# A change to a kernel

A Trainium2 kernel in raw Bass. Each change is traced through the code before it is run; then its result is given, and at the end why.

## The inputs

From the reference program:

~~~python
D_MODEL = 1024
BATCH = 1
SEQ = 2048
DEPTH = 1
DEC_BATCH = 8
DEC_SEQ = 8
PAST_LEN = 16384
PAGE_SIZE = 128
CONV_WIDTH = D_MODEL // 2
CONV_KERNEL = 31
HEAD_DIM = 64
RWKV_WIDTH = D_MODEL
RWKV_HEADS = RWKV_WIDTH // HEAD_DIM
DECAY_RANK = 64
ICLR_RANK = 64
GATE_RANK = 128
GLU_COLS = 2 * CONV_WIDTH
RW_START = GLU_COLS
RW_COLS = 3 * RWKV_WIDTH + DECAY_RANK + ICLR_RANK + GATE_RANK
GATE_START = RW_START + RW_COLS
IN_COLS = GATE_START + 2 * D_MODEL
N_GROUPS = 4
EXPERTS_PER_GROUP = 8
N_EXPERTS = N_GROUPS * EXPERTS_PER_GROUP
TOP_K_IN_GROUP = 2
D_EXPERT = 256
MOE_BLOCK = 128
NORM_EPS = 1e-6
LN_EPS = 1e-5
GN_EPS = 64e-5
kernel_name = "hybrid_conformer_rwkv7_hiermoe_step"
~~~

The reference program's inputs, by name, type and shape:

~~~text
x_prompt: float32 [1, 2048, 1024]
x_sample: float32 [8, 8, 1024]
state_conv: float32 [1, 8, 30, 512]
state_shift: float32 [1, 8, 1024]
state_wkv: float32 [1, 8, 16, 64, 64]
norm1_g: float32 [1, 1024]
w_in: float32 [1, 1024, 6400]
conv_dw_w: float32 [1, 31, 512]
conv_dw_b: float32 [1, 512]
conv_ln_g: float32 [1, 512]
conv_ln_b: float32 [1, 512]
conv_out_w: float32 [1, 512, 1024]
conv_out_b: float32 [1, 1024]
rwkv_mu: float32 [1, 3328]
rwkv_w0: float32 [1, 1024]
rwkv_w2: float32 [1, 64, 1024]
rwkv_a0: float32 [1, 1024]
rwkv_a2: float32 [1, 64, 1024]
rwkv_g2: float32 [1, 128, 1024]
rwkv_k_k: float32 [1, 1024]
rwkv_k_a: float32 [1, 1024]
rwkv_r_k: float32 [1, 16, 64]
rwkv_gn_g: float32 [1, 1024]
rwkv_gn_b: float32 [1, 1024]
rwkv_out_w: float32 [1, 1024, 1024]
w_o: float32 [1, 1024, 1024]
norm2_g: float32 [1, 1024]
router_group_w: float32 [1, 1024, 4]
router_group_b: float32 [1, 4]
router_expert_w: float32 [1, 1024, 32]
router_expert_b: float32 [1, 32]
expert_w_gate: float32 [1, 32, 1024, 256]
expert_w_up: float32 [1, 32, 1024, 256]
expert_w_down: float32 [1, 32, 256, 1024]
final_norm_g: float32 [1024]
~~~

## The kernel

This version passes the check below. Parts that the changes do not touch are left out, as marked.

~~~python
from contextlib import ExitStack
from math import exp
import concourse.bass as bass
from concourse import mybir
P = 128
D = 1024
KC = D // P
NP = 2048
DB, DS = 8, 8
NS = DB * DS
T = NP + NS
TC = T + DB
CW = D // 2
CB = CW // P
CK = 31
HIST = CK - 1
HD = 64
NPAIR = D // P
C = 64
NCH = T // C
RWB = 26
Q, QW = 5, TC // 5
SEG, SW = 6, T // 6
NG, NE, EPG = 4, 32, 8
# ... lines 25 to 27 left out
NT = (T + P - 1) // P
# ... lines 29 to 35 left out
ds = bass.ds
# ... lines 37 to 41 left out
        self.w_down, self.ident, self.masks, self.doubling, self.eye, self.seq = (ins[n] for n in ("w_down", "ident", "masks", "doubling", "eye", "seq"))
        self.state_s, self.norm_f, self.earlier = (ins[n] for n in ("state_s", "norm_f", "earlier"))
# ... lines 44 to 54 left out
    def sb(self, name, shape, dt=F32):
        return self.ctx.enter_context(self.nc.sbuf_tensor(f"{self.name}_{name}", shape, dt))
    def psum(self, name, shape, dt=F32):
        return self.ctx.enter_context(self.nc.psum_tensor(f"{self.name}_{name}", shape, dt))
    def sem(self, name):
        self.sems.append(self.ctx.enter_context(self.nc.semaphore(f"{self.name}_{name}")))
        return self.sems[-1]
# ... lines 62 to 129 left out
def project_block(pe, bank, w, u, waits, bank_ready):
    for q in range(Q):
        waits(q)
        for kc in range(KC):
            mm = pe.matmul(bank[:, q, 0:QW], w[:, kc, :], u[:, kc, q * QW:(q + 1) * QW],
                           start=kc == 0, stop=kc == KC - 1)
        mm.then_inc(bank_ready, 1)
def project_glu(nc, g):
    with Phase(nc, "glu") as ph:
        w = ph.sb("w", [P, 2, KC, P])
        sig = ph.sb("sig", [P, TC])
        bank = ph.psum("bank", [P, Q, 512])
# ... lines 142 to 145 left out
        last = Q - 1
# ... lines 147 to 206 left out
        bank = ph.psum("bank", [P, Q, 512])
# ... lines 208 to 273 left out
        bank = ph.psum("bank", [P, Q, 512])
# ... lines 275 to 335 left out
def prepare_recurrence(nc, g):
    with Phase(nc, "prep") as ph:
# ... lines 338 to 340 left out
        rows = {n: ph.sb(n, [P, T]) for n in
# ... lines 342 to 351 left out
        consts_set, in_ready, keep_set, pp_ready, g_stored, alpha_stored, rho_stored, beta_stored, kappa_stored, bonus_stored = (
            ph.sem(n) for n in ("consts_set", "in_ready", "keep_set", "pp_ready", "g_stored", "alpha_stored", "rho_stored",
                                "beta_stored", "kappa_stored", "bonus_stored"))
        sq_ready, lw_ready, sum_ready, before_ready, kk0_ready, rn_ready, kk_ready, t1_ready, kp_ready, b_ready, \
            lam_ready, lam_before_ready, lam_inv_ready, alpha_ready, rho_ready, rk_ready, kappa_ready, beta_ready, \
            ends_ready, ln_ready = credit = [ph.sem(n) for n in (
# ... lines 358 to 360 left out
        lora_done, lora_read, head_done, head_read = (
            ph.sem(n) for n in ("lora_done", "lora_read", "head_done", "head_read"))
        seg = [slice(s * SW, (s + 1) * SW) for s in range(SEG)]
        stores = ((g_stored, 16), (alpha_stored, 16), (rho_stored, 16), (beta_stored, 16), (kappa_stored, 16), (bonus_stored, 16))
        with ph.block() as block:
# ... lines 366 to 384 left out
            def _(sp):
                for s, n in stores:
                    sp.sem_inc(s, n)
                with sp.Fori(0, NPAIR) as p:
                    def chunked(i):
                        return g.zc[:, :, i, ds(p, 1), :].rearrange("c p a t -> p c (a t)")
                    def row(x):
                        return x[:, :].rearrange("p (c t) -> p c t", t=C)
# ... lines 393 to 403 left out
            def _(pe):
# ... lines 405 to 408 left out
                with pe.Fori(0, NPAIR) as p:
                    pe.wait_ge(lora_loaded, p * 16 + 16)
                    for s in range(SEG):
                        pe.wait_ge(lora_read, p * SEG + (s + 1))
                        for j, x in enumerate((lora_in, lora_in, gate_in)):
                            mm = pe.matmul(lora_bank[:, j, s % 2, 0:SW], lora_w[:, j, :], x[:, seg[s]], start=True, stop=True)
                        mm.then_inc(lora_done, 1)
                    for h, (ready, x) in enumerate(((sq_ready, RK), (rk_ready, RK))):
# ... lines 417 to 421 left out
            def _(act):
# ... lines 423 to 426 left out
                act.activation(lora_in[0:C, :], lora_in[0:C, :], ACT.Tanh).then_inc(in_ready, 1)
                act.activation(gate_in[:, :], gate_in[:, :], ACT.Sigmoid).then_inc(in_ready, 1)
                act.wait_ge(par_loaded, 16)
                with act.Fori(0, NPAIR) as p:
                    def last(s):
# ... lines 432 to 436 left out
                    last(before_ready)
                    last(sum_ready)
                    act.wait_ge(beta_stored, p * 16 + 16)
                    act.wait_ge(g_stored, p * 16 + 16)
                    for s in range(SEG):
# ... lines 442 to 444 left out
                        act.copy(G[:, seg[s]], lora_bank[:, 2, s % 2, 0:SW]).then_inc(lora_read, 1)
# ... lines 446 to 456 left out
            def _(dve):
# ... lines 458 to 467 left out
                dve.memset(keep[:, 0:NP:C], 0.0)
                dve.memset(keep[:, NP:T:DS], 0.0).then_inc(keep_set, 1)
                dve.wait_ge(par_loaded, 16)
                dve.tensor_scalar(par[:, :, 4], par[:, :, 3], -1.0, 1.0, ALU.mult, ALU.add).then_inc(keep_set, 1)
                dve.wait_ge(keep_set, 3)
                with dve.Fori(0, NPAIR) as p:
# ... lines 474 to 487 left out
                    dve.tensor_tensor_scan(L[:, :], keep[:, :], W[:, :], 0.0, ALU.mult, ALU.add).then_inc(sum_ready, 1)
# ... lines 489 to 492 left out
                    dve.tensor_scalar(W[:, :], A[:, :], pp[:, 3:4], pp[:, 4:5], ALU.mult, ALU.add).then_inc(t1_ready, 1)
# ... lines 494 to 505 left out
                    dve.tensor_copy(g.lam_p[:, pd, :].rearrange("p a c -> p (a c)"), X2[:, C - 1:NP:C])
# ... lines 507 to 513 left out
                    dve.tensor_tensor(X3[:, :], X3[:, :], k[:, :], ALU.mult).then_inc(kappa_ready, 1)
                    dve.wait_ge(v_loaded, p * 16 + 16)
                    dve.wait_ge(bonus_stored, p * 16 + 16)
                    for s in range(SEG):
                        dve.wait_ge(head_done, p * (2 * SEG) + (SEG + s + 2))
                        dve.tensor_tensor(B[:, seg[s]], head_bank[:, s % 2, 0:SW], v[:, seg[s]], ALU.mult).then_inc(head_read, 1)
def recurrence(nc, g):
# ... lines 521 to 530 stand in the diff
        tt = ph.sb("tt", [P, NPAIR, C])
        zt = ph.sb("zt", [P, NPAIR, C])
        ws = ph.sb("ws", [P, NPAIR, HD])
        us = ph.sb("us", [P, NPAIR, HD])
        qt, rt, vt = (ph.sb(n, [P, 2, NPAIR, C]) for n in ("qt", "rt", "vt"))
        ys = ph.sb("ys", [P, 2, NPAIR, C])
        BD = [P, NPAIR, 2, C]
        beta_bd, kappa_bd, v_bd, a_bd, t_bd, u_bd, state_bd = single = [
            ph.sb(n, BD) for n in ("beta_bd", "kappa_bd", "v_bd", "a_bd", "t_bd", "u_bd", "state_bd")]
        alpha_bd, bt_bd, tt_bd, vt_bd, betat_bd, kappat_bd = double = [
            ph.sb(n, [P, 2] + BD[1:]) for n in ("alpha_bd", "bt_bd", "tt_bd", "vt_bd", "betat_bd", "kappat_bd")]
        bank = ph.psum("bank", [P, 8, NPAIR, C])
# ... lines 543 to 559 stand in the diff
        half = [slice(0, HD), slice(HD, P)]
        NPC = NCH - 1
        def spread(copy, dst, src):
            copy(dst[half[0], :, 0, :], src[half[0]])
            return copy(dst[half[1], :, 1, :], src[half[1]])
        def over_pairs(m, n=NPAIR):
            return m.unsqueeze(1).to_broadcast([m.shape[0], n, m.shape[1]])
        passed, dve_passed = ph.sem("passed"), ph.sem("dve_passed")
# ... lines 568 to 591 stand in the diff
                sp.wait_ge(bv_ready, NPAIR + 1)
                sp.dma_start(g.wkv_s, states_s[:, :, :, :]).then_inc(state_stored, 16)
                sp.wait_ge(state_stored, 32)
                sp.wait_ge(y_stored[0], 16 * (NPC // 2) + 32)
                sp.wait_ge(y_stored[1], 16 * (NPC // 2) + 16)
            @block.gpsimd
            def _(pool):
                for t in (*single, state):
                    pool.memset(t[:], 0.0)
                for t in double:
                    op = pool.memset(t[:], 0.0)
# ... lines 603 to 624 stand in the diff
                    pool.sem_inc(passed, 1)
                    spread(pool.tensor_copy, vt_bd[:, u], vt[:, u]).then_inc(vt_bd_ready, 1)
                def advance_u(c):
                    pool.wait_ge(u_ready, c + 2)
                    pool.wait_ge(y_done, c + 2)
                    pool.sem_inc(passed, 1)
                    spread(pool.tensor_copy, u_bd, us).then_inc(u_bd_ready, 1)
                def advance_state(c):
                    pool.wait_ge(state_ready, c + 2)
# ... lines 634 to 662 stand in the diff
                spread(pool.tensor_copy, beta_bd, z[:, 0, 1]).then_inc(expanded, 1)
# ... lines 664 to 759 stand in the diff
                    ahead(i * 2 + 2, 0, i * 2 + 1)
# ... lines 761 to 767 stand in the diff
                        pe.wait_ge(masked, n * NPAIR + a + 1)
# ... lines 769 to 819 stand in the diff
                    ahead(i * 2 + 2, 0, i * 2 + 1)
                ahead(NPC - 1, 1, NPC - 2)
                ahead(NPC, 0, NPC - 1)
                advance_y(NPC, 0)
# ... lines 824 to 858 stand in the diff
                def advance_u(c):
                    dve.wait_ge(u_done, c + 3)
# ... lines 861 to 868 stand in the diff
                def ahead(c, u, m=0, advance=None):
# ... lines 870 to 884 stand in the diff
                    ahead(i * 2 + 2, 0, 0, i * 2 + 1)
                ahead(NPC - 1, 1, 0, NPC - 2)
                ahead(NPC, 0, 1, NPC - 1)
                c = NPC
                by_seq = seq[:, :].unsqueeze(2).to_broadcast([P, DB, HD])
                dve.sem_inc(masked, 1)
                dve.sem_inc(cross_picked, 1)
                for n, out in enumerate((ws, read_s)):
                    for a in range(NPAIR):
# ... lines 894 to 896 left out
                        dve.tensor_tensor(picked[:, :, :], bank[:, W_BANK], by_seq, ALU.mult).then_inc(masked, 1)
                        dve.wait_ge(masked, k + 2)
                        dve.tensor_reduce(out[:, a, :], picked[:, :, :].rearrange("p b v -> p v b"), AX.X, ALU.add).then_inc(cross_picked, 1)
                dve.wait_ge(cross_picked, 2 * NPAIR + 1)
                dve.wait_ge(w_done, c + 3)
                dve.tensor_tensor(ws[:, :, :], bank[:, W_BANK], ws[:, :, :], ALU.add).then_inc(w_ready, 1)
                advance_u(c)
                dve.sem_inc(bv_ready, 1)
                dve.wait_ge(u_ready, c + 2)
                dve.wait_ge(y_done, c + 3)
                zf = z[:, 0].rearrange("p i a t -> p (i a t)")
                for a in range(NPAIR):
                    if a:
                        dve.wait_ge(s_done, NPC + 2 + a)
                    for j, x in enumerate((vt[:, 0, a, :], us[:, a, :])):
# ... lines 912 to 919 stand in the diff
    with Phase(nc, "finish") as ph:
        buf = {n: ph.sb(n, [P, 2, T]) for n in ("y", "bonus", "gate")}
        sq = ph.sb("sq", [P, T])
        rstd = ph.sb("rstd", [P, T])
        heads = ph.sb("heads", [P, P])
        means = ph.sb("means", [P, P])
# ... lines 926 to 928 left out
        bank = ph.psum("bank", [P, SEG, 512])
        loaded = [ph.sem("loaded0"), ph.sem("loaded1")]
        par_loaded, consts_set, pp_ready, mean_done, centred, squared, var_done, ln_ready, rstd_ready, scaled, biased, \
            mixed_ready, conv_mean, conv_centred, conv_squared, conv_var, conv_ln, conv_rstd, conv_scaled, conv_sig, \
            conv_ready = (
                ph.sem(n) for n in (
# ... lines 935 to 939 left out
        with ph.block() as block:
            @block.sync
            def _(sp):
                sp.dma_start(par[:, :, :], g.norm_par).then_inc(par_loaded, 16)
                with sp.Fori(0, NPAIR // 2) as i:
                    for u in range(2):
                        sp.wait_ge(mixed_ready, i * 2 + (u + 1))
                        for x, src in ((y, g.y), (bonus, g.bonus), (gate, g.go)):
                            sp.dma_start(x[:, u], src[ds(i * 2 + u, 1)].rearrange("a p t -> p (a t)")).then_inc(loaded[u], 16)
            @block.tensor
            def _(pe):
                pe.wait_ge(consts_set, 5)
                with pe.Fori(0, NPAIR // 2) as i:
                    for u in range(2):
# ... lines 954 to 956 left out
                        for s in range(SEG):
                            mm = pe.matmul(bank[:, s, 0:SW], heads[:, :], y[:, u, seg[s]], start=True, stop=True)
                        mm.then_inc(mean_done, 1)
                        pe.wait_ge(squared, p + 1)
                        for s in range(SEG):
                            mm = pe.matmul(bank[:, s, 0:SW], heads[:, :], sq[:, seg[s]], start=True, stop=True)
                        mm.then_inc(var_done, 1)
                pe.wait_ge(ln_ready, NPAIR + 1)
                for s in range(SEG):
                    for b in range(CB):
                        mm = pe.matmul(bank[:, s, 0:SW], means[:, :], g.conv[:, b, seg[s]], start=b == 0, stop=b == CB - 1)
                mm.then_inc(conv_mean, 1)
# ... lines 969 to 1006 left out
            def _(dve):
# ... lines 1008 to 1017 left out
                with dve.Fori(0, NPAIR // 2) as i:
                    for u in range(2):
# ... lines 1020 to 1030 left out
                        dve.scalar_tensor_tensor(yu, yu, pp[:, 1:2], bonus[:, u], ALU.add, ALU.add).then_inc(biased, 1)
# ... lines 1032 to 1042 left out
                for b in range(CB):
                    dve.wait_ge(conv_sig, b + 1)
                    dve.scalar_tensor_tensor(g.conv[:, b, :], g.conv[:, b, :], par[:, 3, b:b + 1], sq[:, :],
                                             ALU.add, ALU.mult).then_inc(conv_ready, 1)
def mix_branches(nc, g):
    with Phase(nc, "branch") as ph:
# ... lines 1049 to 1054 left out
        bank = ph.psum("bank", [P, 2, 2, 512])
        w_loaded = [ph.sem("w_loaded0"), ph.sem("w_loaded1")]
        gate_loaded = [ph.sem("gate_loaded0"), ph.sem("gate_loaded1")]
        bias_loaded, bank_ready, bank_free, bb_ready, gated_ready, m_ready, m_free = (
            ph.sem(n) for n in ("bias_loaded", "bank_ready", "bank_free", "bb_ready", "gated_ready",
                                "m_ready", "m_free"))
        m_stored = ph.pool_dma_sem("m_stored")
        with ph.block() as block:
# ... lines 1063 to 1082 left out
            def _(pe):
                with pe.Fori(0, KC // 2) as i:
                    for u in range(2):
                        cb = i * 2 + u
                        pe.wait_ge(w_loaded[u], i * 16 + 16)
                        for q in range(Q):
# ... lines 1089 to 1091 left out
                            for src, b, k0, kn in ((g.mixed, 0, 0, KC), (g.conv, 1, KC, CB)):
                                for kc in range(kn):
                                    mm = pe.matmul(bank[:, b, (q + u) % 2, 0:n], w[:, u, k0 + kc, :], src[:, kc, q * QW:q * QW + n],
# ... lines 1095 to 1122 left out
def route(nc, g):
    with Phase(nc, "route") as ph:
# ... lines 1125 to 1128 left out
        ident = ph.sb("ident", [P, P])
# ... lines 1130 to 1159 left out
        padded, ends, starts, zeros = (ph.sb(n, [P, NE]) for n in ("padded", "ends", "starts", "zeros"))
# ... lines 1161 to 1166 left out
        bank = ph.psum("bank", [P, 8, 512])
# ... lines 1168 to 1180 left out
        passed = ph.sem("passed")
        with ph.block() as block:
            @block.sync
            def _(sp):
# ... lines 1185 to 1190 left out
                def load(t, u):
                    sp.wait_ge(x2_ready, t + 1)
                    sp.dma_start(m[:, u], g.m[:, :, ds(t * P, P)].rearrange("k p t -> p k t")).then_inc(m_loaded[u], 16)
                    sp.dma_start(x[:, u], g.x[ds(t * P, P)]).then_inc(x_loaded[u], 16)
                def store(t, u):
                    sp.wait_ge(x2_ready, t + 3)
                    sp.dma_start(g.x2[ds(t * P, P)], x2[:, u]).then_inc(x2_stored[u], 16)
                    sp.wait_ge(h_ready, t + 1)
                    sp.dma_start(g.h[ds(t * P, P)], h[:, u]).then_inc(h_stored[u], 16)
# ... lines 1200 to 1209 left out
            def _(pe):
                pe.wait_ge(consts_loaded, 16 * NCONST)
                pe.wait_ge(consts_set, 1)
                def tile(t, u):
                    pe.wait_ge(m_loaded[u], t * 8 + (16 - 8 * u))
                    pe.wait_ge(x2_ready, t + 2)
                    for n in range(2):
                        for kc in range(KC):
                            mm = pe.matmul(bank[:, n], m[:, u, kc, :], w_o[:, kc, n * 512:(n + 1) * 512], start=kc == 0, stop=kc == KC - 1)
# ... lines 1219 to 1221 left out
                    for kc in range(KC):
                        mm = pe.transpose(bank[:, 2 + kc // 4, (kc % 4) * P:(kc % 4 + 1) * P], h[:, u, kc * P:(kc + 1) * P], ident[:, :])
# ... lines 1224 to 1226 left out
                    for kc in range(KC):
                        mm = pe.matmul(bank[:, 4, 0:NG + NE], hT[:, kc, :], rw[:, kc, :], start=kc == 0, stop=kc == KC - 1)
# ... lines 1229 to 1378 left out
def run_experts(nc, g):
    DEPTH = 2
    HW = 2 * DE
# ... lines 1382 to 1384 left out
        ident = ph.sb("ident", [P, P])
        rows = ph.sb("rows", [P, DEPTH], I32)
# ... lines 1387 to 1393 left out
        bank = ph.psum("bank", [P, 8, 512])
# ... lines 1395 to 1401 left out
        passed = ph.sem("passed")
# ... lines 1403 to 1497 left out
        rows = ph.sb("rows", [P, 2, 2], I32)
# ... lines 1499 to 1507 left out
        passed = ph.sem("passed")
# ... lines 1509 to 1519 left out
                def load(t, u):
                    sp.wait_ge(out_ready, t + 1)
                    sp.dma_start(x2[:, u], g.x2[ds(t * P, P)]).then_inc(x2_loaded[u], 16)
                def store(t, u, n):
                    sp.wait_ge(out_ready, t + 3)
                    sp.dma_start(g.y_out[ds(t * P, n)], out[0:n, u]).then_inc(out_stored[u], 16)
# ... lines 1526 to 1584 left out
    g.zc = scratch("zc", [NCH, P, 4, NPAIR, C])
# ... lines 1586 to 1694 left out
~~~

## The check

Each version is built for the chip and then run in the instruction-level simulator with its race detector on. The run must end, and the outputs must be finite and agree with the reference within bounds. A version can fail by a data race, a semaphore race, a deadlock, NaN or inf, wrong values, a read of memory that it has not written, or a refusal by the build. The simulator fills memory that was never written with NaN and refuses most reads of bytes that still belong to an earlier tile. The race detector takes semaphore waits and drains, with what follows from them, as order. Queue order serves between TensorE's matmuls and transposes, except in the row-tile case below; on another engine it does not order a compute instruction's write after an earlier compute instruction's read, whatever the distance. It also counts as data races, when nothing orders them, two engines on one PSUM bank and 32-partition quadrant, reads included; two matmuls from different row tiles of one tiling mode into one bank and quadrant; and two Pool instructions in which different Q7 cores both read or both write the same 16 partitions, the cores being counted from each operand's start partition. A wait on an engine's compute instruction covers its earlier compute instructions. Most reads of SBUF or PSUM bytes last written under another tensor's name are refused, padding included.

## Change 1, to the kernel above

~~~diff
--- before.py
+++ after.py
@@ -521,10 +521,12 @@
     LEVELS = 5
     with Phase(nc, "wkv") as ph:
         z = ph.sb("z", [P, 2, 4, NPAIR, C])
+        rho = ph.sb("rho", [P, 2, NPAIR, C])
         v = ph.sb("v", [P, 2, NPAIR, C])
         masks = ph.sb("masks", [P, 2, 5, C])
         doubling = ph.sb("doubling", [P, LEVELS, C], I32)
         eye = ph.sb("eye", [P, C])
+        ident = ph.sb("ident", [P, P])
         seq = ph.sb("seq", [P, DB])
         state = ph.sb("state", [P, NPAIR, HD])
         grown = ph.sb("grown", [P, NPAIR, HD])
@@ -543,17 +545,19 @@
         states_s = ph.sb("states_s", [P, NPAIR, DB, HD])
         picked = ph.sb("picked", [P, DB, HD])
         read_s = ph.sb("read_s", [P, NPAIR, HD])
-        T_BANK, Z_BANK, X_BANK, B3, B4, W_BANK, Y_BANK, S_BANK = range(8)
+        T_BANK, Z_BANK, X_BANK, TURN_BANK, W_BANK, YS_BANK = 0, 2, 3, 4, 6, 7
         z_loaded, v_loaded = ([ph.sem(f"{n}_loaded{u}") for u in range(2)] for n in ("z", "v"))
         y_stored = [ph.sem("y_stored0"), ph.sem("y_stored1")]
+        rho_loaded = [ph.sem("rho_loaded0"), ph.sem("rho_loaded1")]
+        tt_bd_ready = [ph.sem("tt_bd_ready0"), ph.sem("tt_bd_ready1")]
         consts_loaded, state_stored, cleared, expanded, aq_done, br_done, a_done, vt_done, betat_done, kappat_done, \
             t_done, z_done, x_done, tt_ready, q_ready, br_ready, a_ready, vt_ready, betat_ready, kappat_ready, \
-            t_ready, z_ready, tt_bd_ready, vt_bd_ready, w_done, w_ready, u_done, u_ready, u_bd_ready, y_done, y_ready, \
+            t_ready, z_ready, vt_bd_ready, w_done, w_ready, u_done, u_ready, u_bd_ready, y_done, y_ready, \
             s_done, grown_ready, state_ready, state_bd_ready, cross_done, masked, cross_read, cross_picked, masked_tt, bv_ready = (
                 ph.sem(n) for n in (
                     "consts_loaded", "state_stored", "cleared", "expanded", "aq_done", "br_done", "a_done", "vt_done",
                     "betat_done", "kappat_done", "t_done", "z_done", "x_done", "tt_ready", "q_ready", "br_ready",
-                    "a_ready", "vt_ready", "betat_ready", "kappat_ready", "t_ready", "z_ready", "tt_bd_ready",
+                    "a_ready", "vt_ready", "betat_ready", "kappat_ready", "t_ready", "z_ready",
                     "vt_bd_ready", "w_done", "w_ready", "u_done", "u_ready", "u_bd_ready", "y_done", "y_ready",
                     "s_done", "grown_ready", "state_ready", "state_bd_ready", "cross_done", "masked", "cross_read",
                     "cross_picked", "masked_tt", "bv_ready"))
@@ -568,24 +572,36 @@
         with ph.block() as block:
             @block.sync
             def _(sp):
-                for dst, src in ((masks, g.masks), (doubling, g.doubling), (eye, g.eye), (seq, g.seq), (states_s, g.state_s)):
+                for dst, src in ((masks, g.masks), (doubling, g.doubling), (eye, g.eye), (seq, g.seq), (states_s, g.state_s), (ident, g.ident)):
                     sp.dma_start(dst[:], src).then_inc(consts_loaded, 16)
                 sp.sem_inc(y_stored[0], 16)
                 sp.sem_inc(y_stored[1], 16)
                 def load(c, u):
-                    sp.wait_ge(y_done, c + 1)
+                    sp.wait_ge(expanded, c + 1)
+                    sp.wait_ge(a_done, c + 1)
                     sp.dma_start(z[:, u].rearrange("p i a t -> p (i a t)"),
                                  g.zc[ds(c, 1)].rearrange("c p i a t -> p (c i a t)")).then_inc(z_loaded[u], 16)
                     sp.dma_start(v[:, u], g.xm[2 * NPAIR:3 * NPAIR, :, ds(c * C, C)].rearrange("a p t -> p a t")).then_inc(v_loaded[u], 16)
+                def load_rho(c, u):
+                    sp.wait_ge(y_done, c + 1)
+                    sp.dma_start(rho[:, u], g.zc[ds(c, 1), :, 1].rearrange("c p a t -> p (c a) t")).then_inc(rho_loaded[u], 16)
                 def store(c, u):
-                    sp.wait_ge(consts_loaded, 80)
+                    sp.wait_ge(consts_loaded, 96)
                     sp.wait_ge(y_ready, c + 2)
                     sp.dma_start(g.y[:, :, ds(c * C, C)].rearrange("a p t -> p a t"), ys[:, u]).then_inc(y_stored[u], 16)
                 load(0, 0)
-                with sp.Fori(0, NPC // 2) as i:
-                    for u in range(2):
-                        load(i * 2 + (u + 1), 1 - u)
+                load_rho(0, 0)
+                load(1, 1)
+                load_rho(1, 1)
+                with sp.Fori(0, NPC // 2 - 1) as i:
+                    for u in range(2):
+                        load(i * 2 + (u + 2), u)
                         store(i * 2 + u, u)
+                        load_rho(i * 2 + (u + 2), u)
+                load(NPC, 0)
+                store(NPC - 2, 0)
+                load_rho(NPC, 0)
+                store(NPC - 1, 1)
                 sp.wait_ge(state_ready, NPC + 1)
                 sp.dma_start(g.wkv_p, state[:, :, :]).then_inc(state_stored, 16)
                 store(NPC, 0)
@@ -603,22 +619,16 @@
                 op.then_inc(cleared, 1)
                 pool.wait_ge(cleared, 1)
                 pool.sem_inc(state_bd_ready, 1)
-                pool.sem_inc(tt_bd_ready, 1)
+                pool.sem_inc(expanded, 2)
                 def prepare(c, u):
                     pool.wait_ge(z_loaded[u], c * 8 + (16 - 8 * u))
                     pool.wait_ge(v_loaded[u], c * 8 + (16 - 8 * u))
                     pool.wait_ge(kappat_done, c + 1)
                     pool.wait_ge(w_done, c + 1)
                     pool.sem_inc(passed, 1)
-                    for dst, src in ((alpha_bd[:, u], z[:, u, 0]), (beta_bd, z[:, u, 2]), (kappa_bd, z[:, u, 3]), (v_bd, v[:, u])):
+                    for dst, src in ((beta_bd, z[:, u, 2]), (kappa_bd, z[:, u, 3]), (alpha_bd[:, u], z[:, u, 0]), (v_bd, v[:, u])):
                         op = spread(pool.tensor_copy, dst, src)
                     op.then_inc(expanded, 1)
-                def spread_tt(c, u, l):
-                    pool.wait_ge(tt_ready, c * (LEVELS + 1) + (LEVELS + 2 + l))
-                    if l == 0:
-                        pool.wait_ge(u_done, c + 1)
-                    pool.sem_inc(passed, 1)
-                    spread(pool.tensor_copy, tt_bd[:, u], tt).then_inc(tt_bd_ready, 1)
                 def spread_vt(c, u):
                     pool.wait_ge(vt_ready, c + 1)
                     pool.wait_ge(y_done, c + 1)
@@ -634,29 +644,21 @@
                     pool.wait_ge(y_done, c + 3)
                     pool.sem_inc(passed, 1)
                     spread(pool.tensor_copy, state_bd, state).then_inc(state_bd_ready, 1)
-                def ahead(c, u, advance=None):
-                    prepare(c, u)
-                    if advance is None:
-                        spread_tt(c, u, 0)
-                        spread_vt(c, u)
-                        for l in range(1, LEVELS + 1):
-                            spread_tt(c, u, l)
-                        return
-                    spread_tt(c, u, 0)
+                def ahead(c, u, advance=None, more=True):
                     spread_vt(c, u)
-                    spread_tt(c, u, 1)
-                    advance_u(advance)
-                    spread_tt(c, u, 2)
-                    spread_tt(c, u, 3)
-                    advance_state(advance)
-                    spread_tt(c, u, 4)
-                    spread_tt(c, u, 5)
+                    if advance is not None:
+                        advance_u(advance)
+                    if more:
+                        prepare(c + 1, 1 - u)
+                    if advance is not None:
+                        advance_state(advance)
+                prepare(0, 0)
                 ahead(0, 0)
                 with pool.Fori(0, NPC // 2 - 1) as i:
                     ahead(i * 2 + 1, 1, i * 2)
                     ahead(i * 2 + 2, 0, i * 2 + 1)
                 ahead(NPC - 1, 1, NPC - 2)
-                ahead(NPC, 0, NPC - 1)
+                ahead(NPC, 0, NPC - 1, more=False)
                 pool.wait_ge(cleared, 1)
                 pool.wait_ge(kappat_done, NPC + 2)
                 pool.sem_inc(passed, 1)
@@ -664,96 +666,118 @@
                 advance_u(NPC)
                 pool.wait_ge(cleared, 1)
                 pool.wait_ge(cross_picked, 2 * NPAIR + 1)
-                pool.wait_ge(expanded, NPC + 2)
+                pool.wait_ge(expanded, NPC + 4)
                 pool.sem_inc(passed, 1)
                 spread(pool.tensor_copy, state_bd, read_s).then_inc(state_bd_ready, 1)
             @block.tensor
             def _(pe):
-                for s, n in ((kappat_done, 1), (w_done, 2), (u_done, 2), (y_done, 2), (s_done, 2)):
+                for s, n in ((kappat_done, 1), (w_done, 2), (u_done, 2), (y_done, 2), (s_done, 2), (a_done, 2)):
                     pe.sem_inc(s, n)
                 pe.wait_ge(cleared, 1)
-                pe.wait_ge(consts_loaded, 80)
-                def pairs(out, *terms):
+                pe.wait_ge(consts_loaded, 96)
+                def pairs(b, *terms, rows=range(NPAIR), padded=True):
+                    for a in rows:
+                        n = 2 if padded and a < NPAIR - 1 else 1
+                        for k, (lhs, rhs) in enumerate(terms):
+                            mm = pe.matmul(bank[:, b, a:a + n].rearrange("p a t -> p (a t)"), lhs[:, a].rearrange("p h t -> p (h t)"),
+                                           rhs[:, a:a + n].rearrange("p a t -> p (a t)"),
+                                           start=k == 0, stop=k == len(terms) - 1)
+                    return mm
+                def double(b, lhs, rhs):
                     for a in range(NPAIR):
-                        for n, (lhs, rhs) in enumerate(terms):
-                            mm = pe.matmul(out(a), lhs[:, a].rearrange("p h t -> p (h t)"), rhs(a),
-                                           start=n == 0, stop=n == len(terms) - 1)
+                        mm = pe.matmul(bank[:, b + a // 4, 2 * (a % 4):2 * (a % 4) + 2, :], lhs[:, a].rearrange("p h t -> p (h t)"),
+                                       rhs[:, :, a, :], start=True, stop=True)
                     return mm
-                def flat(b):
-                    return lambda a: bank[:, b, a, :]
-                def wide(b):
-                    return lambda a: bank[:, b + a // 4, 2 * (a % 4):2 * (a % 4) + 2, :]
+                def turn(b, x):
+                    for a in range(NPAIR):
+                        mm = pe.transpose(bank[:, b + a // 4, 2 * (a % 4):2 * (a % 4) + 2, :].rearrange("p h t -> p (h t)"),
+                                          x[:, a].rearrange("p h t -> p (h t)"), ident[:, :])
+                    return mm
                 def products(c, u):
-                    pe.wait_ge(expanded, c + 1)
+                    pe.wait_ge(expanded, c + 3)
                     pe.wait_ge(tt_ready, c * (LEVELS + 1) + (LEVELS + 1))
-                    pairs(wide(T_BANK), (beta_bd, lambda a: z[:, u, 0:2, a, :])).then_inc(aq_done, 1)
+                    double(T_BANK, beta_bd, z[:, u, 0:2]).then_inc(aq_done, 1)
+                    double(Z_BANK, kappa_bd, z[:, u, 0:2]).then_inc(br_done, 1)
                     pe.wait_ge(kappat_ready, c + 1)
-                    pairs(wide(X_BANK), (kappa_bd, lambda a: z[:, u, 0:2, a, :])).then_inc(br_done, 1)
-                    pe.wait_ge(betat_ready, c + 1)
-                    pairs(flat(B4), (alpha_bd[:, u], lambda a: z[:, u, 2, a, :])).then_inc(a_done, 1)
-                def turn_v_beta(c):
-                    pe.wait_ge(br_ready, c + 1)
-                    pairs(flat(B3), (v_bd, lambda a: eye[:, :])).then_inc(vt_done, 1)
+                    pairs(TURN_BANK, (alpha_bd[:, u], z[:, u, 2])).then_inc(a_done, 1)
+                def turn_v(c):
                     pe.wait_ge(a_ready, c + 1)
-                    pairs(flat(B4), (beta_bd, lambda a: eye[:, :])).then_inc(betat_done, 1)
+                    turn(TURN_BANK, v_bd).then_inc(vt_done, 1)
+                def turn_beta(c):
+                    pe.wait_ge(vt_ready, c + 1)
+                    turn(TURN_BANK, beta_bd).then_inc(betat_done, 1)
                 def turn_kappa(c):
-                    pe.wait_ge(vt_ready, c + 1)
-                    pairs(flat(B3), (kappa_bd, lambda a: eye[:, :])).then_inc(kappat_done, 1)
-                def level(c, u, l):
+                    pe.wait_ge(betat_ready, c + 2)
+                    turn(TURN_BANK, kappa_bd).then_inc(kappat_done, 1)
+                def level_z(c, l):
                     pe.wait_ge(tt_ready, c * (LEVELS + 1) + (LEVELS + 2 + l))
                     pe.wait_ge(a_ready, c + 1)
-                    pairs(flat(Z_BANK), (a_bd, lambda a: tt[:, a, :])).then_inc(z_done, 1)
-                    pe.wait_ge(tt_bd_ready, c * (LEVELS + 1) + (l + 2))
-                    pairs(flat(T_BANK), (tt_bd[:, u], lambda a: eye[:, :])).then_inc(t_done, 1)
-                def level_close(c, l):
+                    pairs(Z_BANK, (a_bd, tt)).then_inc(z_done, 1)
+                def level_t(c, u, l):
+                    for h in range(2):
+                        pe.wait_ge(tt_bd_ready[h], c * (LEVELS + 1) + (l + 2))
+                    turn(T_BANK, tt_bd[:, u]).then_inc(t_done, 1)
+                def level_x(c, l):
                     pe.wait_ge(t_ready, c * LEVELS + (l + 1))
                     pe.wait_ge(z_ready, c * LEVELS + (l + 1))
-                    pairs(flat(X_BANK), (t_bd, lambda a: zt[:, a, :])).then_inc(x_done, 1)
+                    pairs(X_BANK, (t_bd, zt)).then_inc(x_done, 1)
                 def w_products(c, u):
                     pe.wait_ge(vt_ready, c + 1)
                     pe.wait_ge(state_ready, c + 1)
                     pe.wait_ge(u_ready, c + 1)
-                    pairs(flat(W_BANK), (bt_bd[:, u], lambda a: vt[:, u, a, :]),
-                          (alpha_bd[:, u], lambda a: state[:, a, :])).then_inc(w_done, 1)
+                    pairs(W_BANK, (bt_bd[:, u], vt[:, u]), (alpha_bd[:, u], state)).then_inc(w_done, 1)
                 def u_products(c, u):
-                    pe.wait_ge(tt_bd_ready, c * (LEVELS + 1) + (LEVELS + 2))
+                    for h in range(2):
+                        pe.wait_ge(tt_bd_ready[h], c * (LEVELS + 1) + (LEVELS + 2))
                     pe.wait_ge(w_ready, c + 1)
-                    pairs(flat(W_BANK), (tt_bd[:, u], lambda a: ws[:, a, :])).then_inc(u_done, 1)
+                    pairs(W_BANK, (tt_bd[:, u], ws)).then_inc(u_done, 1)
+                def y_products(c, u, rows):
+                    if rows[0] == 0:
+                        pe.wait_ge(vt_bd_ready, c + 1)
+                        pe.wait_ge(state_bd_ready, c + 1)
+                        pe.wait_ge(u_bd_ready, c + 1)
+                        pe.wait_ge(q_ready, c + 1)
+                        pe.wait_ge(rho_loaded[u], c * 8 + (16 - 8 * u))
+                        pe.wait_ge(grown_ready, c + 1)
+                    mm = pairs(YS_BANK, (vt_bd[:, u], rt[:, u]), (state_bd, rho[:, u]), (u_bd, qt[:, u]), rows=rows)
+                    if rows[-1] == NPAIR - 1:
+                        mm.then_inc(y_done, 1)
                 def state_products(c, u):
                     pe.wait_ge(u_ready, c + 2)
                     pe.wait_ge(kappat_ready, c + 2)
                     pe.wait_ge(betat_ready, c + 2)
-                    pairs(flat(S_BANK), (kappat_bd[:, u], lambda a: vt[:, u, a, :]),
-                          (betat_bd[:, u], lambda a: us[:, a, :])).then_inc(s_done, 1)
-                def y_products(c, u, read):
-                    pe.wait_ge(vt_bd_ready, c + 1)
-                    pe.wait_ge(state_bd_ready, c + 1)
-                    pe.wait_ge(u_bd_ready, c + 1)
-                    pe.wait_ge(q_ready, c + 1)
-                    pe.wait_ge(y_ready, c + 1)
-                    pairs(flat(Y_BANK), (vt_bd[:, u], lambda a: rt[:, u, a, :]), (state_bd, read),
-                          (u_bd, lambda a: qt[:, u, a, :])).then_inc(y_done, 1)
+                    pe.wait_ge(y_ready, c + 2)
+                    pairs(YS_BANK, (kappat_bd[:, u], vt[:, u]), (betat_bd[:, u], us)).then_inc(s_done, 1)
                 def ahead(c, u, advance=None):
                     def back(step, *a):
                         if advance is not None:
                             step(advance, 1 - u, *a)
+                    products(c, u)
+                    level_z(c, 0)
+                    level_t(c, u, 0)
                     back(w_products)
-                    products(c, u)
+                    level_x(c, 0)
+                    turn_v(c)
+                    level_z(c, 1)
+                    turn_beta(c)
+                    level_t(c, u, 1)
                     back(u_products)
-                    turn_v_beta(c)
-                    level(c, u, 0)
+                    level_x(c, 1)
                     turn_kappa(c)
-                    level_close(c, 0)
+                    level_z(c, 2)
+                    level_t(c, u, 2)
+                    back(y_products, range(0, 2))
+                    level_x(c, 2)
+                    back(y_products, range(2, 4))
+                    level_z(c, 3)
+                    level_t(c, u, 3)
+                    back(y_products, range(4, 6))
+                    level_x(c, 3)
+                    back(y_products, range(6, 8))
+                    level_z(c, 4)
+                    level_t(c, u, 4)
                     back(state_products)
-                    level(c, u, 1)
-                    level_close(c, 1)
-                    level(c, u, 2)
-                    back(y_products, lambda a: z[:, 1 - u, 1, a, :])
-                    level_close(c, 2)
-                    level(c, u, 3)
-                    level_close(c, 3)
-                    level(c, u, 4)
-                    level_close(c, 4)
+                    level_x(c, 4)
                 ahead(0, 0)
                 with pe.Fori(0, NPC // 2 - 1) as i:
                     ahead(i * 2 + 1, 1, i * 2)
@@ -761,7 +785,7 @@
                 ahead(NPC - 1, 1, NPC - 2)
                 ahead(NPC, 0, NPC - 1)
                 c = NPC
-                pe.wait_ge(expanded, c + 2)
+                pe.wait_ge(expanded, c + 4)
                 pe.wait_ge(u_ready, c + 1)
                 for n, lhs in enumerate((alpha_bd[:, 0], beta_bd)):
                     for a in range(NPAIR):
@@ -769,51 +793,77 @@
                         pe.matmul(bank[:, W_BANK].rearrange("p a t -> p (a t)"), lhs[:, a].rearrange("p h t -> p (h t)"),
                                   states_s[:, a].rearrange("p b v -> p (b v)"), start=True, stop=True).then_inc(cross_done, 1)
                 pe.wait_ge(masked, 2 * NPAIR + 1)
-                pairs(flat(W_BANK), (bt_bd[:, 0], lambda a: vt[:, 0, a, :])).then_inc(w_done, 1)
+                pairs(W_BANK, (bt_bd[:, 0], vt[:, 0])).then_inc(w_done, 1)
                 u_products(c, 0)
                 pe.wait_ge(state_bd_ready, c + 2)
-                y_products(c, 0, lambda a: eye[:, :])
+                pe.wait_ge(vt_bd_ready, c + 1)
+                pe.wait_ge(u_bd_ready, c + 1)
+                pe.wait_ge(q_ready, c + 1)
+                pe.wait_ge(grown_ready, c + 1)
+                pairs(YS_BANK, (vt_bd[:, 0], rt[:, 0]), (state_bd, eye[:, :].unsqueeze(1).to_broadcast([P, NPAIR, C])),
+                      (u_bd, qt[:, 0]), padded=False).then_inc(y_done, 1)
+                pe.wait_ge(y_ready, c + 2)
                 pe.wait_ge(kappat_ready, c + 2)
                 pe.wait_ge(betat_ready, c + 2)
                 for a in range(NPAIR):
-                    pe.wait_ge(grown_ready, NPC + a)
+                    pe.wait_ge(grown_ready, NPC + a + 1)
                     pe.wait_ge(cross_read, 2 * a + 2)
-                    pe.matmul(bank[:, S_BANK].rearrange("p a t -> p (a t)"), kappat_bd[:, 0, a].rearrange("p h t -> p (h t)"),
+                    pe.matmul(bank[:, YS_BANK].rearrange("p a t -> p (a t)"), kappat_bd[:, 0, a].rearrange("p h t -> p (h t)"),
                               z[:, 0].rearrange("p i a t -> p (i a t)")[:, 0:DB * HD], start=True, stop=False)
-                    pe.matmul(bank[:, S_BANK].rearrange("p a t -> p (a t)"), betat_bd[:, 0, a].rearrange("p h t -> p (h t)"),
+                    pe.matmul(bank[:, YS_BANK].rearrange("p a t -> p (a t)"), betat_bd[:, 0, a].rearrange("p h t -> p (h t)"),
                               z[:, 0].rearrange("p i a t -> p (i a t)")[:, DB * HD:2 * DB * HD], start=False, stop=True).then_inc(s_done, 1)
             @block.scalar
             def _(act):
                 act.sem_inc(betat_ready, 1)
                 act.sem_inc(kappat_ready, 1)
                 act.sem_inc(y_ready, 1)
+                act.sem_inc(tt_bd_ready[0], 1)
                 act.wait_ge(cleared, 1)
-                def turn_v_beta(c, u):
+                turned = bank[:, TURN_BANK:TURN_BANK + 2].rearrange("p b (a h) t -> p (b a) h t", h=2)
+                turned_t = bank[:, T_BANK:T_BANK + 2].rearrange("p b (a h) t -> p (b a) h t", h=2)
+                def gather(copy, dst, src, last):
+                    for h in range(2):
+                        op = copy(dst(h), src[half[h], :, h, :])
+                    op.then_inc(last, 1)
+                def turn_v(c, u):
                     act.wait_ge(vt_done, c + 1)
-                    act.wait_ge(y_done, c + 1)
-                    act.copy(vt[:, u], bank[:, B3]).then_inc(vt_ready, 1)
+                    act.wait_ge(s_done, c + 1)
+                    gather(act.copy, lambda h: vt[half[h], u], turned, vt_ready)
+                def turn_beta(c, u):
                     act.wait_ge(betat_done, c + 1)
-                    spread(lambda o, x: act.mul(o, x, -1.0), betat_bd[:, u], bank[:, B4]).then_inc(betat_ready, 1)
+                    gather(lambda o, x: act.mul(o, x, -1.0), lambda h: betat_bd[half[h], u, :, h, :], turned, betat_ready)
                 def turn_kappa(c, u):
                     act.wait_ge(kappat_done, c + 2)
-                    spread(act.copy, kappat_bd[:, u], bank[:, B3]).then_inc(kappat_ready, 1)
-                def level(c, l):
+                    gather(act.copy, lambda h: kappat_bd[half[h], u, :, h, :], turned, kappat_ready)
+                def level_t(c, l):
                     act.wait_ge(t_done, c * LEVELS + (l + 1))
-                    spread(act.copy, t_bd, bank[:, T_BANK]).then_inc(t_ready, 1)
+                    gather(act.copy, lambda h: t_bd[half[h], :, h, :], turned_t, t_ready)
+                def spread_tt(c, u, l):
+                    act.wait_ge(tt_ready, c * (LEVELS + 1) + (LEVELS + 2 + l))
+                    if l == 0:
+                        act.wait_ge(u_done, c + 1)
+                    act.copy(tt_bd[half[0], u, :, 0, :], tt[half[0]]).then_inc(tt_bd_ready[0], 1)
                 def advance_y(c, u):
                     act.wait_ge(y_done, c + 3)
                     act.wait_ge(y_stored[u], c * 8 + (16 - 8 * u))
-                    act.copy(ys[:, u], bank[:, Y_BANK]).then_inc(y_ready, 1)
+                    act.copy(ys[:, u], bank[:, YS_BANK]).then_inc(y_ready, 1)
                 def ahead(c, u, advance=None):
-                    turn_v_beta(c, u)
-                    level(c, 0)
+                    spread_tt(c, u, 0)
+                    level_t(c, 0)
+                    spread_tt(c, u, 1)
+                    turn_v(c, u)
+                    turn_beta(c, u)
+                    level_t(c, 1)
+                    spread_tt(c, u, 2)
                     turn_kappa(c, u)
-                    level(c, 1)
-                    level(c, 2)
+                    level_t(c, 2)
+                    spread_tt(c, u, 3)
+                    level_t(c, 3)
+                    spread_tt(c, u, 4)
                     if advance is not None:
                         advance_y(advance, 1 - u)
-                    level(c, 3)
-                    level(c, 4)
+                    level_t(c, 4)
+                    spread_tt(c, u, 5)
                 ahead(0, 0)
                 with act.Fori(0, NPC // 2 - 1) as i:
                     ahead(i * 2 + 1, 1, i * 2)
@@ -824,35 +874,46 @@
             @block.vector
             def _(dve):
                 dve.sem_inc(tt_ready, LEVELS + 1)
+                dve.sem_inc(grown_ready, 1)
+                dve.sem_inc(tt_bd_ready[1], 1)
                 dve.sem_inc(u_ready, 1)
                 dve.sem_inc(state_ready, 1)
                 dve.wait_ge(cleared, 1)
-                dve.wait_ge(consts_loaded, 80)
+                dve.wait_ge(consts_loaded, 96)
                 wide_aq = bank[:, T_BANK:T_BANK + 2].rearrange("p b (a w) t -> p (b a) w t", w=2)
-                wide_br = bank[:, X_BANK:X_BANK + 2].rearrange("p b (a w) t -> p (b a) w t", w=2)
+                wide_br = bank[:, Z_BANK:Z_BANK + 2].rearrange("p b (a w) t -> p (b a) w t", w=2)
+                def spread_tt(c, u, l):
+                    dve.wait_ge(tt_ready, c * (LEVELS + 1) + (LEVELS + 2 + l))
+                    if l == 0:
+                        dve.wait_ge(u_done, c + 1)
+                    dve.tensor_copy(tt_bd[half[1], u, :, 1, :], tt[half[1]]).then_inc(tt_bd_ready[1], 1)
                 def products(c, u, m):
                     dve.wait_ge(aq_done, c + 1)
-                    dve.wait_ge(tt_bd_ready, c * (LEVELS + 1) + 1)
+                    for h in range(2):
+                        dve.wait_ge(tt_bd_ready[h], c * (LEVELS + 1) + 1)
                     dve.tensor_tensor(tt[:, :, :], wide_aq[:, :, 0, :], over_pairs(masks[:, m, 0]), ALU.mult).then_inc(masked_tt, 1)
                     dve.wait_ge(y_done, c + 1)
                     dve.tensor_tensor(qt[:, u], wide_aq[:, :, 1, :], over_pairs(masks[:, m, 1]), ALU.mult).then_inc(q_ready, 1)
                     dve.wait_ge(masked_tt, c + 1)
                     dve.tensor_tensor(tt[:, :, :], tt[:, :, :], over_pairs(eye[:, :]), ALU.add).then_inc(tt_ready, 1)
+                    spread_tt(c, u, 0)
                     dve.wait_ge(br_done, c + 1)
                     for h in range(2):
                         dve.tensor_tensor(bt_bd[half[h], u, :, h, :], wide_br[half[h], :, 0, :], over_pairs(masks[half[h], m, 2]), ALU.mult)
                     dve.tensor_tensor(rt[:, u], wide_br[:, :, 1, :], over_pairs(masks[:, m, 3]), ALU.mult).then_inc(br_ready, 1)
-                    dve.wait_ge(a_done, c + 1)
+                    dve.wait_ge(a_done, c + 3)
                     for h in range(2):
-                        op = dve.tensor_tensor(a_bd[half[h], :, h, :], bank[half[h], B4], over_pairs(masks[half[h], m, 4]), ALU.mult)
+                        op = dve.tensor_tensor(a_bd[half[h], :, h, :], bank[half[h], TURN_BANK], over_pairs(masks[half[h], m, 4]), ALU.mult)
                     op.then_inc(a_ready, 1)
                 def level_z(c, l):
                     dve.wait_ge(z_done, c * LEVELS + (l + 1))
                     dve.tensor_copy(zt[:, :, :], bank[:, Z_BANK]).then_inc(z_ready, 1)
-                def level_x(c, l):
+                def level_x(c, u, l):
                     dve.wait_ge(x_done, c * LEVELS + (l + 1))
+                    dve.wait_ge(tt_bd_ready[1], c * (LEVELS + 1) + (l + 2))
                     dve.sem_inc(dve_passed, 1)
                     dve.copy_predicated(tt[:, :, :], over_pairs(doubling[:, l]), bank[:, X_BANK]).then_inc(tt_ready, 1)
+                    spread_tt(c, u, l + 1)
                 def advance_w(c):
                     dve.wait_ge(w_done, c + 3)
                     dve.tensor_copy(ws[:, :, :], bank[:, W_BANK]).then_inc(w_ready, 1)
@@ -861,8 +922,8 @@
                     dve.tensor_copy(us[:, :, :], bank[:, W_BANK]).then_inc(u_ready, 1)
                 def advance_state(c):
                     dve.wait_ge(s_done, c + 3)
-                    dve.tensor_tensor(grown[:, :, :], bank[:, S_BANK], state[:, :, :], ALU.add).then_inc(grown_ready, 1)
-                    dve.wait_ge(grown_ready, c + 1)
+                    dve.tensor_tensor(grown[:, :, :], bank[:, YS_BANK], state[:, :, :], ALU.add).then_inc(grown_ready, 1)
+                    dve.wait_ge(grown_ready, c + 2)
                     dve.wait_ge(state_bd_ready, c + 1)
                     dve.tensor_tensor(state[:, :, :], grown[:, :, :], g.lam_p[:, :, ds(c, 1)].to_broadcast([P, NPAIR, HD]),
                                       ALU.mult).then_inc(state_ready, 1)
@@ -870,15 +931,19 @@
                     def back(step):
                         if advance is not None:
                             step(advance)
+                    products(c, u, m)
+                    level_z(c, 0)
                     back(advance_w)
-                    products(c, u, m)
+                    level_x(c, u, 0)
+                    level_z(c, 1)
                     back(advance_u)
-                    level_z(c, 0)
-                    level_x(c, 0)
+                    level_x(c, u, 1)
+                    for l in (2, 3):
+                        level_z(c, l)
+                        level_x(c, u, l)
+                    level_z(c, 4)
                     back(advance_state)
-                    for l in range(1, LEVELS):
-                        level_z(c, l)
-                        level_x(c, l)
+                    level_x(c, u, 4)
                 ahead(0, 0)
                 with dve.Fori(0, NPC // 2 - 1) as i:
                     ahead(i * 2 + 1, 1, 0, i * 2)
@@ -912,8 +977,8 @@
                         dve.tensor_tensor(zf[:, j * DB * HD:(j + 1) * DB * HD].rearrange("p (b v) -> p b v", b=DB),
                                           x.unsqueeze(1).to_broadcast([P, DB, HD]), by_seq, ALU.mult).then_inc(cross_read, 1)
                     dve.wait_ge(s_done, NPC + 3 + a)
-                    dve.tensor_tensor(picked[:, :, :], bank[:, S_BANK], states_s[:, a], ALU.add).then_inc(grown_ready, 1)
-                    dve.wait_ge(grown_ready, NPC + a + 1)
+                    dve.tensor_tensor(picked[:, :, :], bank[:, YS_BANK], states_s[:, a], ALU.add).then_inc(grown_ready, 1)
+                    dve.wait_ge(grown_ready, NPC + a + 2)
                     dve.tensor_tensor(states_s[:, a], picked[:, :, :],
                                       g.lam_s[:, a, :].unsqueeze(2).to_broadcast([P, DB, HD]), ALU.mult).then_inc(bv_ready, 1)
 def finish_mixing(nc, g):
~~~

### Trace

1. The hunks, in order.
   - Buffers: `rho` and `ident` are added.
   - Banks become T 0-1, Z 2, X 3, TURN 4-5, W 6, YS 7.
   - Semaphores: `rho_loaded[2]` and `tt_bd_ready[2]` are new; `expanded` and `a_done` are offset by 2.
   - SP: `load` runs two chunks ahead, `load_rho` is new, and the constants wait becomes 96.
   - Pool: `prepare` moves a chunk ahead and `spread_tt` goes.
   - PE: `pairs` writes padded outputs, `turn` uses transposes, and `y_products` is split by rows.
   - ACT and DVE: `gather`, each half of `spread_tt`, new step orders.
   - Decode tail: the `grown_ready` counts shift by one, and `YS_BANK` replaces two banks.

2. Padded `pairs`. For a=0, n=2, columns 0-127 are written from `rhs[:, 0:2]`; slot 1 then holds garbage. a=1 starts with `start=True` and overwrites slots 1-2. Every term of one `a` accumulates over the same columns, and a=7 has n=1. `start` clears bits and not data, so finished slots stay, and splitting y into four row groups changes nothing. The broadcast `eye` operand uses `padded=False`. Values hold.

3. `turn`. The inputs are block diagonal, with zeros from `pool.memset`. The 128x128 transpose puts block h at rows 64h and columns 64h. `src[half[h], :, h, :]` takes exactly that block, which equals the old product with `eye`. Eight outputs of 128 floats fill two banks. `ident` arrives under its own name before `consts_loaded` 96 = 6*16.

4. Space, per partition. z 16384, rho 4096, v 4096, constants 4640, state and grown 4096, tt/zt/ws/us 8192, qt/rt/vt 12288, ys 4096, single 28672, double 49152, states_s 16384, picked and read_s 4096: 156192 bytes. The resident tensors are not all printed, so the full total cannot be formed; growth is 4608 bytes.

5. z reuse. NCH=33, NPC=32. `expanded` is 2 at the start and c+3 after `prepare(c)`; `a_done` likewise. `load(2,0)` waits for 3 on both, so chunk 0's Pool reads and PE reads are over. Middle: `load(17)` waits for 18 = 15+3. Last: `load(32)` waits for 33 = 30+3. The final `beta_bd` spread makes `expanded` 36 = NPC+4, which PE and Pool await. `z[:, 0, 1]` is still loaded for that spread.

6. Pool deadlock? `prepare(c+1)` needs `kappat_done >= c+2`, reached by `turn_kappa(c)`, which precedes PE's y rows. `advance_u(c-1)` comes before it, so `u_bd_ready` is available to y. `load(c+1)` sits behind `store(c-2)` and `load_rho(c)`, both served by chunk c-2's y in `ahead(c-1)`. No cycle. `w_done >= c+1` protects `alpha_bd[:, u]`.

7. Could tt be overwritten while ACT still copies it? DVE's `level_x(l)` waits `x_done`; PE's `level_x` waits `t_ready`; ACT raises that after `t_done`; PE's `level_t` awaited `tt_bd_ready[0]` and `[1]`. The chain covers ACT's half, and DVE awaits its own half directly. At a chunk change both must reach 6c+1: 1, 7, ..., 193. For `tt_bd[:, u]`, `u_done >= c+1` means chunk c-2 has been read; at later levels `tt_ready` follows `x_done`.

8. PSUM. The br products use banks 2-3, freed by `tt_ready >= 6c+6`. `level_z(c,0)` awaits `a_ready`, which covers DVE's reads for bt and rt although `br_ready` is no longer awaited. TURN goes a, v, beta, kappa, each behind `a_ready`, `vt_ready`, `betat_ready >= c+2`, then the next chunk's `kappat_ready >= c+2`. YS: y awaits `grown_ready >= c+1`, s awaits `y_ready >= c+2`. In `ahead(1)` these are 1 and 2. Closed, by bank as the Trainium skill's PSUM page asks.

9. Step orders. PE z0, t0, w, x0 meets DVE z0, advance_w, x0. z1, t1, u, x1 meets z1, advance_u, x1. z4, t4, s, x4 meets z4, advance_state, x4. ACT does `spread_tt(4)` before `advance_y`, so PE can finish t4 and wait for `y_ready`. No deadlock. `turn_v(c)` awaits `s_done >= c+1`, hence chunk c-2's last reads of vt, betat_bd and kappat_bd; Pool's read of vt is covered through `vt_bd_ready` before y.

10. Decode counts. `y_done` ends at 35 = c+3; `s_done` for a=0 is 35 = NPC+3. `grown_ready` after chunk 31 is 33; DVE's a=0 gives 34 = NPC+2, and PE's a=1 awaits 34. `y_ready >= c+2` holds the state matmuls behind ACT's copy. These agree.

11. rho, first to last. `load_rho(0)` and `(1)` meet the initial `y_done` 2. `load_rho(c)` awaits c+1, chunk c-2's y. `y_products(c,u)` awaits `c*8 + (16 - 8*u)`: 16 for c=0 and c=1, 256 for c=30.
   - Who consumes `load_rho(NPC, 0)`? It raises `rho_loaded[0]` to 17*16 = 272.
   - PE's last `y_products` call is `ahead(NPC, 0, NPC - 1)`, for c=31 and buffer 1. Chunk 32's y is written inline with `(state_bd, eye...)` and has no rho wait.
   - No printed wait reaches 272.

12. Does a later wait cover that DMA? SP's closing waits are on `state_stored` and `y_stored`, raised by other DMAs. The Trainium skill's DMA page says completion is not FIFO per issuing engine and that only the full count shows that a DMA's data landed. So neither the write of `rho[:, 0]` nor the +16 on `rho_loaded[0]` is ordered before the phase's end.

13. Consequence. `sem` appends every semaphore to `self.sems`, which suggests a clear at phase exit; the exit code is left out. A clear there would be unordered with this increment. Failing that, `finish_mixing` may reuse rho's bytes and meet the unfinished write. A phase exit that orders outstanding DMAs would close both. SP's explicit closing waits on its stores suggest that the exit does not do this by itself.

14. Weighing. The banks, tt copies, counts and step orders close. The one access left open in this trace is the unused `load_rho(NPC, 0)`, present on every schedule, its own count of 272 awaited by nothing printed. The semaphore clear would come before any byte reuse, so the likeliest failure is a semaphore race on `rho_loaded[0]`, then a data race on rho's bytes. A pass remains possible through the unseen exit.

Verdict before the run: it fails with a semaphore race (chance of passing: 40 in 100).

### Result

The version passed the check.

## Why change 1 passed

A near version failed with a data race:

~~~text
RaceCondition: Single-core race (core 0)
WRITE(wkv_tt) without proper synchronization with prior op READ(wkv_tt) which is DVE instruction #669, but this WRITE is only synchronized with DVE instructions through #668.
Prior Instruction I-4050 : DVE TensorCopy wait:S[wkv_tt_ready]>=12 out=[dt.float32@wkv_tt_bd_set+131136:[[2048, 64], [128, 8], [1, 64]]] in=[dt.float32@wkv_tt_set+32768:[[512, 64], [1, 512]]]  update:S[wkv_tt_bd_ready1]++1
[cut]
~~~

From that version to this one:

~~~diff
--- before.py
+++ after.py
@@ -890,5 +890,6 @@
                 def products(c, u, m):
                     dve.wait_ge(aq_done, c + 1)
-                    dve.wait_ge(tt_bd_ready[0], c * (LEVELS + 1) + 1)
+                    for h in range(2):
+                        dve.wait_ge(tt_bd_ready[h], c * (LEVELS + 1) + 1)
                     dve.tensor_tensor(tt[:, :, :], wide_aq[:, :, 0, :], over_pairs(masks[:, m, 0]), ALU.mult).then_inc(masked_tt, 1)
                     dve.wait_ge(y_done, c + 1)
@@ -910,4 +911,5 @@
                 def level_x(c, u, l):
                     dve.wait_ge(x_done, c * LEVELS + (l + 1))
+                    dve.wait_ge(tt_bd_ready[1], c * (LEVELS + 1) + (l + 2))
                     dve.sem_inc(dve_passed, 1)
                     dve.copy_predicated(tt[:, :, :], over_pairs(doubling[:, l]), bank[:, X_BANK]).then_inc(tt_ready, 1)
~~~

The place most easily broken is `tt`. Pool's `spread_tt` gave way to an ACT copy of `tt[half[0]]` and a DVE copy of `tt[half[1]]`, so DVE now reads `tt` and then overwrites it on its own queue. By the check's rule, queue order there does not order a write after an earlier read.

Levels 0 to 4 are covered twice: PE's `level_t` awaits both `tt_bd_ready[h]` before the chain to `x_done`, and `level_x` awaits `tt_bd_ready[1]`. The level 5 copy has no such chain. PE awaits it only after the next chunk's `products`, in that chunk's first `level_t` and in `u_products`, and the `aq_done` of `products` follows `tt_ready`, not the copy. In DVE's `products`, `dve.wait_ge(tt_bd_ready[h], c * (LEVELS + 1) + 1)` orders the write: for c=1 it needs 7, the initial 1 plus six copies.

The near version awaited only `tt_bd_ready[0]`. Its message names a DVE read waiting for `wkv_tt_ready` >= 12 and raising `wkv_tt_bd_ready1`: chunk 0, l=5. The write's own line is cut, but the next write of `tt` in the code is chunk 1's masking multiply, and its `aq_done` covers DVE only through the level 4 `copy_predicated`, just before that copy. The other added wait, in `level_x`, is already implied by PE's chain.

The unconsumed `load_rho(NPC, 0)` drew no complaint. Whether any rule orders it is not shown; the pass settles nothing about its landing on a chip.

The trace in hindsight. Steps 12 to 14 went wrong. Step 13 says `self.sems` "suggests a clear at phase exit" and that such a clear "would be unordered", and step 14 ranks this above a pass. No printed line clears a semaphore there or shows that `finish_mixing` gets rho's bytes, so a possibility was treated as a finding.

Step 12 also set aside the later `y_stored` waits by the DMA page alone. What those waits cover was never worked out: SP issues `store(NPC, 0)` after `load_rho(NPC, 0)` and then awaits `y_stored[0]` at `16 * (NPC // 2) + 32`, which is 288, the initial 16 plus 17 stores. The check's rule on compute instructions does not speak of DMAs, but the DMA page denies such an order only on engines that the later DMA does not use, so the place was likely closed rather than a fault.

Step 11's count of 272 is right. Step 7 closed the real risk correctly, though it did not single out the level 5 copy, which has no chain through PE.

To carry over. When a copy moves onto the engine that later overwrites its source, find for the last copy of each chunk a wait that covers that copy, such as one on its own semaphore, or an explicit drain, before the next chunk's write. Before counting an unconsumed prefetch as a fault, look for a wait that covers it, its own or one on a later DMA of the same queue and engines.
